# A change to a kernel

A Trainium2 kernel in raw Bass. Each change is traced through the code before it is run; then its result is given, and at the end why.

## The inputs

From the reference program:

~~~python
D_MODEL = 2048
BATCH = 1
SEQ = 256
DEPTH = 1
D_MIX = D_MODEL
D_FOURIER = D_MIX // 2
N_FOURIER_GROUPS = 4
FOURIER_GROUP = D_FOURIER // N_FOURIER_GROUPS
D_MLSTM = D_MIX - D_FOURIER
N_MLSTM_HEADS = 4
HEAD_V = D_MLSTM // N_MLSTM_HEADS
HEAD_QK = HEAD_V // 2
D_QK = N_MLSTM_HEADS * HEAD_QK
N_GATES = 4 * N_MLSTM_HEADS
D_IN = D_FOURIER + 2 * D_QK + 2 * D_MLSTM + N_GATES
CHUNK = 64
D_FF = 5632
CONV_W = 3
N_MOD = 6
EPS = 1e-6
M_INIT = -1e30
SSM_WIDTH = 1024
SSM_GROUP = 16
SSM_GROUPS = SSM_WIDTH // SSM_GROUP
SSM_STATE = 64
DT_MIN = 1e-3
DT_MAX = 1e-1
N_HEADS = 16
N_KV = 4
HEADS_PER_KV = N_HEADS // N_KV
HEAD_DIM = 64
CMP_LEN = 32
CMP_STRIDE = 16
CMP_HID = 256
SEL_BLOCK = 64
N_SEL = 16
WINDOW = 512
Q_BLOCK = 128
SEL_FORCE = 1e4
NEG_INF = -1e30
N_BUCKETS = 32
MAX_DIST = 1024
Q_COLS = N_HEADS * HEAD_DIM
KV_COLS = N_KV * HEAD_DIM
NSA_GATE_COLS = 3 * N_HEADS
IN_COLS = SSM_WIDTH + Q_COLS + 6 * KV_COLS + NSA_GATE_COLS + 2 * D_MODEL
def setup_inputs(seed=0):
    out = dict(first_inputs(seed))
    for name, value in second_inputs(seed + 1).items():
        if name != "x":
            out[name + "_2"] = value
    return out
def setup_inputs(seed=0):
    import zlib
    import numpy as np
    out = dict(_drawn_inputs(seed))
    spreads = {}
    factors = {'norm1_w': 6.776,
     'mlstm_norm_w': 8.0,
     'norm2_w': 7.417,
     'b_conv': 7.484,
     'ssm_a_re_2': 200.0,
     'cmp_pos_2': 6.415,
     'ffn2_post_g_2': 3.473,
     'ssm_a_im_2': 31.44,
     'ssm_log_dt_2': 33.72,
     'ssm_b_re_2': 43.624,
     'ssm_b_im_2': 43.52,
     'ssm_c_re_2': 43.784,
     'ssm_c_im_2': 43.64}
    for name, (base, spread) in spreads.items():
        noise = np.random.default_rng([zlib.crc32(name.encode()), seed]).standard_normal(out[name].shape)
        drawn = base * np.exp(spread * noise) if base else spread * noise
        out[name] = jnp.asarray(drawn.astype(out[name].dtype))
    for name, factor in factors.items():
        out[name] = (out[name] * factor).astype(out[name].dtype)
    return out
~~~

## The kernel

This version passes the check below. Parts that the changes do not touch are left out, as marked.

~~~python
import math
from contextlib import ExitStack
import numpy as np
import concourse.bass as bass
from concourse import mybir
F32 = mybir.dt.float32
F32R = mybir.dt.float32r
ACT = mybir.ActivationFunctionType
ALU = mybir.AluOpType
AX = mybir.AxisListType
ds = bass.ds
P = 128
T = 256
MT = T // P
D = 2048
KC = D // P
FF = 5632
FC = FF // P
# ... lines 19 to 22 left out
HALF = 1024
ADA = 32
# ... lines 25 to 28 left out
NH, NKV, DH = 16, 4, 64
# ... lines 30 to 34 left out
class Steps:
    def __init__(self, eng, sem):
        self.eng, self.sem, self.n = eng, sem, 0
    def then(self, ins):
        self.n += 1
        ins.then_inc(self.sem, 1)
        self.eng.wait_ge(self.sem, self.n)
def stream_plan():
    order = [("in_tiles", 16, 16), ("in_rows", 16, 16), ("ada2", KC, 0), ("out1", 16, 16)]
    def ffn(n):
        for part, (_, chunks) in enumerate(PARTS):
# ... lines 46 to 49 left out
    order += [("in2", 28, 28), ("gg", 32, 32), ("mix", 20, 16), ("wo", 8, 8), ("out2", 16, 16)]
    ffn(2)
    plan, unit, split = {"ada": (0, 0, ADA)}, ADA, 0
    for name, n, n_split in order:
        plan[name] = (unit, split, n)
        unit += n
        split += n_split
    return plan
# ... lines 58 to 61 left out
def build(nc, I, out):
    plan = stream_plan()
# ... lines 64 to 69 left out
        at = here[0] if at is None else at
# ... lines 71 to 76 left out
    XT = here[0]
    xt_hi = sb("xt_hi", KC * T, F32R)
    xt_lo = sb("xt_lo", KC * T, F32R)
    XN = here[0]
    x_nat = sb("x_nat", MT * D)
    OV = here[0]
    hid_hi = sb("hid_hi", 24 * T, F32R)
    hid_lo = sb("hid_lo", 24 * T, F32R)
    FN = here[0]
    f_nat = sb("f_nat", MT * D)
    RB = here[0]
# ... lines 88 to 91 left out
    scale_cols = sb("scale_cols", 2 * KC)
    csilu = sb("csilu", KC)
# ... lines 94 to 116 left out
    wg_raw = sb("wg_raw", KC * 48)
    wg_hi = sb("wg_hi", KC * 16, F32R, at=FN)
    wg_lo = sb("wg_lo", KC * 16, F32R, at=FN + 3072)
# ... lines 120 to 139 left out
    strips = sb("strips", NH * T, at=FN)
    ps_hi = sb("ps_hi", 8 * T, F32R, at=XN)
    ps_lo = sb("ps_lo", 8 * T, F32R, at=XN + 8192)
    sg_a = sb("sg_a", KC * T, at=XT)
    sg_b = sb("sg_b", KC * T, at=XT + 16384)
    sg_out = sb("sg_out", 4 * T, at=TT + 4096)
    glu_x = sb("glu_x", 2 * 512, at=OV)
    po_hi = sb("po_hi", 8 * T, F32R, at=RB)
    po_lo = sb("po_lo", 8 * T, F32R, at=TT)
    wg2_hi = sb("wg2_hi", KC * 48, F32R, at=XN + 5120)
    wg2_lo = sb("wg2_lo", KC * 48, F32R, at=XN + 13312)
# ... lines 151 to 159 left out
    biasc = sb("biasc", 2 * 240, at=RB + 6144)
    oh_rev = sb("oh_rev", 384, at=FN, parts=33)
    oh_fwd = sb("oh_fwd", 512, at=FN + 1536, parts=33)
    rev_sb = sb("rev_sb", 384, at=FN + 3584, parts=16)
# ... lines 164 to 188 left out
    ps = ctx.enter_context(nc.psum_tensor("ps", [P, 8 * 512], F32))
    gates_dram = nc.dram_tensor("gates_scratch", [2, D], F32).ap()
    rev_dram = nc.dram_tensor("rev_scratch", [16, P, 384], F32).ap()
    bias_dram = nc.dram_tensor("bias_scratch", [P, 480], F32).ap()
    x_dram = nc.dram_tensor("x_scratch", [P, MT * D], F32).ap()
    sg_dram = nc.dram_tensor("sg_scratch", [2 * KC, P, T], F32).ap()
# ... lines 195 to 198 left out
    split_used = sem("split_used")
# ... lines 200 to 203 left out
    names = """const_in tab_in tab_ready tab_turned cols_made c_in c_turned csilu_made mod_made x_in
# ... lines 205 to 211 left out
        swapped vt_made vn_copied oh_in rev_made rev_copied rev_out strips_in biasc_made
        biasc_copied small_in pos_made pos_copied raw_made hn_gelu ht_made ht_copied kv_made
# ... lines 214 to 216 left out
        ang_made cos_made bu_made scan_made back_made y_made y_sum y_hi y_lo
        cc_made rot_made xs_made sg_in glu_a glu_e glu_r wo_sum wo_hi mixed_made
        """.split()
    S = {n: sem(n) for n in names}
    sg_sent = [sem(f"sg_sent{s}") for s in range(4)]
# ... lines 222 to 227 left out
    def bank(b, a=0, n=512, parts=P):
        return ps[0:parts, b * 512 + a:b * 512 + a + n]
# ... lines 230 to 235 left out
    C_CONV = (P, 2 * P, 3 * P)
# ... lines 237 to 245 left out
    def _(sp):
        def load(name, body_units, n_iter, fetch):
            first, split, _ = plan[name]
            def body(i, fresh):
                for u in range(body_units):
# ... lines 251 to 260 left out
                    elif name == "out1" and fresh and u < SLOTS:
                        sp.wait_ge(S["late_acc"], 64 + 2 * (KC - SLOTS + u + 1))
# ... lines 263 to 273 left out
            elif n_iter > start:
                with sp.Fori(start, n_iter) as i:
# ... lines 276 to 284 left out
        def pairs(ws, offs, f0):
            views = [w.rearrange("(k p) n -> p k n", p=P) for w in ws]
            return lambda i, u: [(slot(u % SLOTS).rearrange("p (k n) -> p k n", n=P),
                                  views[u % 2][:, :, ds(i * 2 * P + (offs[u % 2] + (f0 + u // 2) * P), P)])]
        def load_ffn(n):
            f = ffn_w[n]
            for part, (f0, chunks) in enumerate(PARTS):
                load(f"up{n}{part}", 4, chunks // 2, pairs(f["up"], f["off"], f0))
                per_half = chunks // 2
# ... lines 294 to 301 left out
        load("ada2", KC, 1, lambda i, u: [(slot(u % SLOTS), ada[u][:, 4 * D:5 * D])])
# ... lines 303 to 306 left out
        load("gg", 4, 8, tiles(I["w_in_2"], GA_IN2))
# ... lines 308 to 311 left out
        mix_split = plan["mix"][1]
        for x, w in enumerate(("cmp_k_w1_2", "cmp_v_w1_2")):
# ... lines 314 to 331 left out
        for u in range(8):
            sp.wait_ge(split_made, plan["wo"][1] + u - SLOTS + 1)
# ... lines 334 to 341 left out
    def _(pool):
        link = Steps(pool, pool_step)
# ... lines 344 to 367 left out
        for g in range(2):
            last = pool.tensor_copy(tab[32:64, 5, 64 * g:64 * g + 64],
                                    hval[32:64, g:g + 1].to_broadcast([32, 64]))
# ... lines 371 to 392 left out
        def spread_row(src, at=0):
# ... lines 394 to 420 left out
        for c in range(2):
            for k in range(2):
                pool.dma_start(w2[:, c * P + k * DH:c * P + (k + 1) * DH], I["cmp_k_w2_2"][c * P:(c + 1) * P, :]).then_inc(S["small_in"], 16)
        pool.dma_start(w2[:, 2 * P:3 * P].rearrange("p (c n) -> p c n", n=DH),
                       I["cmp_v_w2_2"].rearrange("(c p) n -> p c n", p=P)).then_inc(S["small_in"], 16)
        for k in range(2):
            pool.dma_start(pos2[:, k * DH:(k + 1) * DH], I["cmp_pos_2"]).then_inc(S["small_in"], 16)
        pool.wait_ge(S["norm_turned"], 24)
        pool.dma_start(oh_rev[:, :], I["k_oh_rev"]).then_inc(S["oh_in"], 16)
        pool.dma_start(oh_fwd[:, :], I["k_oh_fwd"]).then_inc(S["oh_in"], 16)
# ... lines 431 to 438 stand in the diff
            pool.dma_start(bc[:, v * 512:(v + 1) * 512].rearrange("p (j c) -> p j c", c=16),
                           I[n].rearrange("(j g) p c -> (g p) j c", g=2)).then_inc(S["s5_in"], 16)
        def load_c(half):
            for v, n in enumerate(("ssm_c_re_2", "ssm_c_im_2")):
# ... lines 443 to 465 left out
        for pr in range(16):
            at = slice(pr % 2 * 512, (pr % 2 + 1) * 512)
            pool.wait_ge(S["scan_made"], pr + 1)
            if pr:
                pool.wait_ge(S["y_made"], pr)
            part = [backs[:, k * 512:(k + 1) * 512] for k in range(4)]
            for k, (w, z) in enumerate(((cosine, z_r), (sine, z_i), (cosine, z_i), (sine, z_r))):
# ... lines 473 to 476 left out
            pool.tensor_tensor(part[2], part[2], part[3], ALU.add).then_inc(S["xs_made"], 1)
            if pr % 2 and pr <= 11:
                pool.wait_ge(S["xs_made"], pr + 1)
                spread_b((pr + 3) // 2)
# ... lines 481 to 497 stand in the diff
        spread_row(I["mix_post_g_2"][0])
        spread_row(I["ffn2_post_g_2"][0])
    rows_index = {n: r for r, n in enumerate(["in_rows", "out1", "down00", "down01", "down10", "down11",
                                              "out2", "down20", "down21"])}
    def rows_cols(half, m, n=0, width=HALF, swapped=False):
        at = m * HALF + n * 512
# ... lines 504 to 525 left out
    def up_phase(eng, split, s2, s3, s1, chunks, split_down, pending=nothing, norm_rest=nothing, unroll=False,
                 middle=None):
# ... lines 528 to 530 left out
                norm_rest()
            if u == 1:
                pending()
        up_body_order(0, first_split, s2, s3, s1)
        if unroll:
# ... lines 536 to 546 stand in the diff
        s3(last, 0)
        split_down(0)
        s1(last + 1, 1)
        split_down(1)
        s2(last + 1, 1)
# ... lines 552 to 559 left out
    def take4(dve, link, q):
# ... lines 561 to 563 left out
        link.then(dve.reciprocal(rs, rs))
        gate = g_nat[:, :].rearrange("p (m h b) -> p h m b", h=NH, b=3)[:, h0:h0 + 4, :, 1 + br]
        link.then(dve.tensor_tensor(rs.rearrange("p (h m) -> p h m", m=2), rs.rearrange("p (h m) -> p h m", m=2),
                                    gate, ALU.mult))
        part = hval[:, :].rearrange("p (x d) -> p x d", d=DH)
        dve.tensor_tensor(part, bank(4 + q % 2).rearrange("p (x d) -> p x d", d=DH),
                          rs.unsqueeze(2).to_broadcast([P, 8, DH]), ALU.mult).then_inc(S["av_taken"], 1)
        dve.wait_ge(S["av_taken"], q + 1)
        dst = o_nat[:, :].rearrange("p (m h d) -> p h m d", m=2, d=DH)[:, h0:h0 + 4]
        dve.tensor_tensor(dst, dst, hval[:, :].rearrange("p (h m d) -> p h m d", m=2, d=DH), ALU.add).then_inc(S["o_added"], 1)
        dve.wait_ge(S["o_added"], q + 1)
    def half_done(eng, name, half):
        eng.wait_ge(split_used, plan[name][1] + plan[name][2] // 2 * (half + 1) + 2)
# ... lines 577 to 583 left out
    def gate_rows(pe, n, b, wg):
        for k in range(KC):
# ... lines 586 to 588 left out
            last = pe.matmul(bank(b, 0, T, n), wl, chunk(xt_hi, k), start=False, stop=k == KC - 1)
# ... lines 590 to 599 left out
    def _(act):
        link = Steps(act, act_step)
        act.sem_inc(S["tile_copied"], 4)
        def split(name, per_body, i, u):
            first, before, _ = plan[name]
            earlier = first // SLOTS
            act.wait_ge(landed[u % SLOTS], (earlier + u // SLOTS + 1 + i * (per_body // SLOTS)) * 16)
            act.wait_ge(split_used, before + u + 1 + i * per_body)
            act.activation(w_hi[:, u % 2 * UNIT:(u % 2 + 1) * UNIT], slot(u % SLOTS), ACT.Copy).then_inc(hi_made, 1)
        def split_glu(g):
            first, before, _ = plan["mix"]
            at = mix_place(g)
            act.wait_ge(landed[at % SLOTS], (first // SLOTS + at // SLOTS + 1) * 16)
            act.wait_ge(split_used, before + g + 1)
            act.activation(w_hi[:, g % 2 * UNIT:(g % 2 + 1) * UNIT], slot(at % SLOTS), ACT.Copy).then_inc(hi_made, 1)
        def squares(e, src, k):
# ... lines 616 to 620 left out
            if PIECES[e] == 4:
                half, m = divmod(k, 2)
                part, to = src[:, m * D + half * HALF:m * D + (half + 1) * HALF], ps[:, 0:HALF]
            else:
                part, to = src[:, k * D:(k + 1) * D], ps[:, 2048:4096]
            act.activation(to, part, ACT.Square, accum_out=stats[:, k:k + 1]).then_inc(S["norm_ssq"], 1)
# ... lines 627 to 629 left out
        def square_sum(e, src, first=0):
            for k in range(first, PIECES[e]):
                squares(e, src, k)
            root(e)
        def second_tile(n, e):
            act.wait_ge(S["norm_rs"], e + 1)
            act.activation(f_nat[:, D:2 * D], x_nat[:, D:2 * D], ACT.Copy, scale=stats[:, 9:10]).then_inc(S["norm_xhat"], 1)
        def norm_begin(e, n, first=0):
            square_sum(e, x_nat, first)
# ... lines 639 to 644 left out
        def ffn(n, e_post):
            conv = ffn_w[n]["conv"]
            for part, (f0, chunks) in enumerate(PARTS):
                name, q0 = f"up{n}{part}", n * FC + f0
                before, pb = plan[name][1], PAIR_BANK[part]
                def split_down(u):
                    split(f"down{n}{part}", chunks, 0, u)
                def e1(j, s):
                    act.wait_ge(split_used, 2 * j + (before + 4))
                    if conv:
                        act.activation(conv_a[:, s * T:(s + 1) * T], bank(pb + s, 0, T), ACT.Identity,
                                       scale=cols[:, ds(j + (C_CONV[1] + f0), 1)],
                                       bias=cols[:, ds(j + (C_CB + f0), 1)])
                        act.activation(conv_v[:, s * T:(s + 1) * T], bank(pb + s, T, T), ACT.Identity,
                                       scale=cols[:, ds(j + (C_CONV[1] + FC + f0), 1)],
# ... lines 660 to 674 left out
                up_phase(act, lambda i, u: split(name, 4, i, u), e2 if conv else e3,
                         e3 if conv else nothing, e1, chunks, split_down,
                         norm_rest=(lambda: norm_split(NORM_OF[n])) if part == 0 else nothing)
                for u in range(2, chunks):
                    split_down(u)
                    if part and u == chunks // 2 + (3 if n else 7):
# ... lines 681 to 685 left out
        act.activation(csilu[:, :], bank(4, 0, KC), ACT.Silu).then_inc(S["csilu_made"], 1)
# ... lines 687 to 700 left out
        with act.Fori(1, 4) as i:
# ... lines 702 to 721 left out
        act.activation(wg_hi[:, 0:KC * 16].rearrange("p (k n) -> p k n", n=16),
# ... lines 723 to 732 left out
        act.activation(crow[:, :], crow[:, :], ACT.Exp, scale=-1.0).then_inc(S["f_act"], 1)
# ... lines 734 to 746 left out
        act.activation(ecols[:, 16:32], ecols[:, 16:32], ACT.Exp, scale=-1.0).then_inc(S["f_act"], 1)
        for h in range(HEADS1):
            act.wait_ge(S["arg_made"], h + 1)
            act.activation(ex1[h % 2][:, :], ex1[h % 2][:, :], ACT.Exp).then_inc(S["exp_made"], 1)
# ... lines 751 to 777 left out
        def waves(pr):
# ... lines 779 to 782 left out
            link.then(act.activation(sine[:, at], trig[:, :], ACT.Sin, scale=6.283185))
            link.then(act.activation(trig[:, :], trig[:, :], ACT.Abs))
            act.activation(cosine[:, at], trig[:, :], ACT.Sin, scale=-6.283185,
# ... lines 786 to 796 left out
        def tile_out(t):
            act.wait_ge(split_used, plan["in2"][1] + t + 3)
            src = bank(TILE_BANK[t % 3], 0, T)
            if t < 28:
                last = act.activation(chunk(pt2, t), src, ACT.Copy, scale=DH ** -0.5 if 8 <= t < 16 else 1.0)
            else:
                if t >= 32:
                    act.wait_ge(sg_sent[t % 4], 16 * ((t - 28) // 4))
                last = act.activation(chunk(sg_out, t % 4), src, ACT.Sigmoid)
            last.then_inc(S["tile_copied"], 1)
        def send_gate(t):
            act.wait_ge(S["tile_copied"], 20 + t + 1)
            act.dma_start(sg_dram[t - 28], chunk(sg_out, t % 4)).then_inc(sg_sent[t % 4], 16)
        for t in range(60):
            if t < 28:
                split("in2", 0, 0, t)
            else:
                split("gg", 0, 0, t - 28)
# ... lines 815 to 824 left out
            elif t == 2:
                act.wait_ge(S["wg_split"], 2)
                act.activation(pc(0), cols[:, C_LDT:C_LDT + ST], ACT.Exp).then_inc(S["p_act"], 1)
            elif t == 4:
                act.wait_ge(S["p_dve"], 1)
                act.activation(pc(4), pc(2), ACT.Exp).then_inc(S["p_act"], 1)
                act.wait_ge(S["p_dve"], 2)
                act.activation(pc(6), pc(5), ACT.Sin, scale=6.283185)
                link.then(act.activation(pc(7), pc(5), ACT.Sin, scale=3.1415925))
                act.activation(pc(7), pc(7), ACT.Square, scale=math.sqrt(2)).then_inc(S["p_act"], 1)
# ... lines 835 to 852 left out
            act.wait_ge(S["vt_made"], br + 1)
            act.activation(v_nat[:, br * 512:(br + 1) * 512], bank(4 + br), ACT.Copy).then_inc(S["vn_copied"], 1)
        send_gate(58)
        split_glu(0)
        tile_out(59)
# ... lines 858 to 868 stand in the diff
                for s in range(4):
                    act.wait_ge(sg_sent[s], 16 * 8)
            act.activation(hid_n[:, x * T:(x + 1) * T], bank(4 + x, 0, T, 60),
                           ACT.Gelu_apprx_tanh).then_inc(S["hn_gelu"], 1)
# ... lines 873 to 897 stand in the diff
                act.wait_ge(S["sc_max"], i + 1)
                for m in range(MT):
                    at = slice(i % 2 * 384 + m * P, i % 2 * 384 + (m + 1) * P + m * P)
                    last = act.activation(soft[:, at], soft[:, at], ACT.Exp,
                                          bias=sm[:, 64 + 2 * i + m:65 + 2 * i + m],
                                          accum_out=sm[:, 128 + 2 * i + m:129 + 2 * i + m])
                last.then_inc(S["sc_exp"], 1)
            if i:
                j = i - 1
                act.wait_ge(S["pt_turned"], j + 1)
                act.activation(turned[:, j % 2 * 384:(j % 2 + 1) * 384], bank(2 + j % 2, 0, 384),
                               ACT.Copy).then_inc(S["pt_copied"], 1)
# ... lines 910 to 922 stand in the diff
                           ACT.Copy).then_inc(S["wo_hi"], 1)
        for w in range(2, 8):
            split("wo", 0, 0, w)
            mixed_hi(w - 2)
        for u in range(16):
# ... lines 928 to 938 left out
    def _(dve):
        link = Steps(dve, dve_step)
        dve.sem_inc(S["hid_made"], 2)
        dve.sem_inc(S["pair_d1"], 2)
        def split(name, per_body, i, u):
            before = plan[name][1]
# ... lines 945 to 948 left out
        def split_glu(g):
            dve.wait_ge(hi_made, plan["mix"][1] + g + 1)
# ... lines 951 to 955 left out
        def inverse_rms(e):
            dve.wait_ge(S["norm_ssq"], pieces_before(e + 1))
            total = stats[:, 0:2]
            if PIECES[e] == 4:
                total = stats[:, 4:6]
                link.then(dve.tensor_tensor(total, stats[:, 0:2], stats[:, 2:4], ALU.add))
            dve.tensor_scalar(stats[:, 4:6], total, 1.0 / D, EPS, ALU.mult, ALU.add).then_inc(S["norm_var"], 1)
            dve.wait_ge(S["norm_std"], e + 1)
            dve.reciprocal(stats[:, 8:10], stats[:, 6:8]).then_inc(S["norm_rs"], 1)
# ... lines 965 to 968 left out
        def norm_finish(n, scale, shift):
            for g in range(9):
                if g < 8:
# ... lines 972 to 974 left out
                    for k in range(2):
# ... lines 976 to 978 left out
                        if shift is None:
                            last = dve.tensor_scalar(dst, src, scale[:, c:c + 1], None, ALU.mult)
                        else:
                            last = dve.tensor_scalar(dst, src, scale[:, c:c + 1],
                                                     shift[:, c:c + 1], ALU.mult, ALU.add)
# ... lines 984 to 987 left out
                    rest(xt_lo[:, at], turn[:, (g - 1) % 2 * 512:((g - 1) % 2 + 1) * 512], xt_hi[:, at],
                         S["norm_done"])
        def ffn(n, finish, norm_rest):
            conv = ffn_w[n]["conv"]
# ... lines 992 to 998 stand in the diff
                        last = dve.tensor_copy(dst, rows_cols(half, m, swapped=True))
                    else:
                        last = dve.tensor_tensor(dst, dst, rows_cols(half, m), ALU.add)
                        if n:
# ... lines 1003 to 1009 left out
            for part, (f0, chunks) in enumerate(PARTS):
                name, q0 = f"up{n}{part}", n * FC + f0
                pb = PAIR_BANK[part]
                def split_down(u):
                    split(f"down{n}{part}", chunks, 0, u)
                def d1(j, s):
# ... lines 1016 to 1021 left out
                    for t, o in ((conv_a, 0), (conv_v, FC)):
                        a = bank(pb + s, 0 if o == 0 else T, T)
                        dve.scalar_tensor_tensor(
                            out=t[:, s * T + 1:(s + 1) * T], in0=a[:, 0:T - 1],
                            scalar=cols[:, ds(j + (C_CONV[0] + o + f0), 1)],
                            in1=t[:, s * T + 1:(s + 1) * T], op0=ALU.mult, op1=ALU.add).then_inc(S["conv_step"], 1)
                    dve.wait_ge(S["conv_step"], 2 * j + (2 * q0 + 2))
                    for t, o in ((conv_a, 0), (conv_v, FC)):
                        a = bank(pb + s, 0 if o == 0 else T, T)
                        last = dve.scalar_tensor_tensor(
                            out=t[:, s * T:(s + 1) * T - 1], in0=a[:, 1:T],
                            scalar=cols[:, ds(j + (C_CONV[2] + o + f0), 1)],
                            in1=t[:, s * T:(s + 1) * T - 1], op0=ALU.mult, op1=ALU.add)
# ... lines 1035 to 1045 left out
                def take_bias():
                    dve.wait_ge(S["rev_made"], 1)
                    dve.tensor_copy(rev_sb[:, :], bank(2, 0, 384, 16))
# ... lines 1049 to 1058 left out
                up_phase(dve, split_up, d2 if conv else d3,
                         d3 if conv else nothing, d1, chunks, split_down,
                         pending=pending if part else nothing,
                         norm_rest=nothing if part else norm_rest, unroll=gating,
                         middle=take_bias if n == 1 and part == 0 else None)
                for u in range(2, chunks):
                    split_down(u)
                    if u == chunks // 2 + 1:
                        take(part, 0)
                    if part and u == chunks // 2 + 5:
# ... lines 1069 to 1071 left out
        def weigh(dst, src, k):
            if k == 0:
                return dve.tensor_scalar(dst, src, csilu[:, 0:1], None, ALU.mult)
            return dve.scalar_tensor_tensor(out=dst, in0=src, scalar=csilu[:, k:k + 1], in1=dst,
                                            op0=ALU.mult, op1=ALU.add)
        def ada(u):
            dve.wait_ge(landed[u % SLOTS], 16 * (u // SLOTS + 1))
            for h in range(2):
                n = 2 * u + h
                if u % KC:
                    dve.wait_ge(S["ada_acc"], n - 1)
                weigh(acc1[:, u // KC * D + h * HALF:u // KC * D + (h + 1) * HALF],
                      stage[:, u % SLOTS * UNIT + h * HALF:u % SLOTS * UNIT + (h + 1) * HALF],
                      u % KC).then_inc(S["ada_acc"], 1)
        def late(first, count):
            for n in range(first, first + count):
# ... lines 1088 to 1091 left out
                elif n < 96:
                    src = stage[:, k % SLOTS * UNIT + h * HALF:k % SLOTS * UNIT + (h + 1) * HALF]
                    dve.wait_ge(landed[k % SLOTS], 16 * ((plan["ada2"][0] + k) // SLOTS + 1))
# ... lines 1095 to 1104 left out
        def take_mod(b, src):
            dve.wait_ge(S["mod_turned"], b + 1)
            dve.tensor_tensor(mod[:, 16 * b:16 * b + 16], src, cols[:, C_ADA + 16 * b:C_ADA + 16 * b + 16],
                              ALU.add).then_inc(S["mod_made"], 1)
        def scale_of(b):
            dve.wait_ge(S["mod_made"], 2 + 3 * b)
            link.then(dve.scalar_tensor_tensor(out=scale_cols[:, b * KC:(b + 1) * KC],
                                               in0=mod[:, 16 + 48 * b:32 + 48 * b], scalar=1.0,
                                               in1=cols[:, C_N1 + KC * b:C_N1 + KC * (b + 1)],
                                               op0=ALU.add, op1=ALU.mult))
        dve.wait_ge(S["csilu_made"], 1)
        for u in range(KC):
            ada(u)
        norm_scale(0)
        for u in range(KC, KC + 8):
            ada(u)
        dve.wait_ge(S["tab_turned"], 1)
        for t, q in enumerate(TABLE_ROWS):
# ... lines 1123 to 1125 left out
        for u in range(KC + 8, ADA):
# ... lines 1127 to 1132 left out
        norm_finish(0, scale_cols[:, 0:KC], mod[:, 0:16])
# ... lines 1134 to 1144 left out
        dve.tensor_tensor(wg_lo[:, 0:KC * 16].rearrange("p (k n) -> p k n", n=16),
                          wg_raw[:, :].rearrange("p (k n) -> p k n", n=48)[:, :, 0:16],
                          wg_hi[:, 0:KC * 16].bitcast(F32).rearrange("p (k n) -> p k n", n=16),
# ... lines 1148 to 1154 left out
        for k in range(4):
            last = dve.tensor_scalar(grow[:, k * T:(k + 1) * T], ps[0:4, 1024 + k * T:1024 + (k + 1) * T],
                                     bgate[0:4, k:k + 1], None, ALU.add)
# ... lines 1158 to 1163 left out
        dve.tensor_scalar(crow[:, :], crow[:, :], 1.0, None, ALU.add).then_inc(S["f_dve"], 1)
        dve.wait_ge(S["f_act"], 2)
        link.then(dve.scalar_tensor_tensor(out=two(lfrow[:, :]), in0=fgates, scalar=0.0,
                                           in1=two(crow[:, :]), op0=ALU.min, op1=ALU.subtract))
# ... lines 1168 to 1170 left out
        for d in range(2):
            last = dve.tensor_tensor_scan(way(rows1, 2 + d, d), ones1[:, :], way(lfrow, d, d), 0.0,
                                          ALU.mult, ALU.add)
# ... lines 1174 to 1179 left out
        dve.tensor_tensor(rows1[:, 512:1024], rows1[:, 512:1024], rows1[:, 1024:1536],
                          ALU.add).then_inc(S["f_dve"], 1)
# ... lines 1182 to 1195 left out
        def exponents(h):
# ... lines 1197 to 1199 left out
            for d in range(2):
                for s in range(2):
                    x = 2 * d + s
                    last = dve.scalar_tensor_tensor(
                        out=ex1[h % 2][:, x * T:(x + 1) * T], in0=mask1[:, x * T:(x + 1) * T],
                        scalar=ecols[:, x * 4 + h:x * 4 + h + 1], in1=bank(3, d * T, T),
                        op0=ALU.add, op1=ALU.subtract)
            last.then_inc(S["arg_made"], 1)
        exponents(0)
        for h in range(HEADS1):
# ... lines 1210 to 1238 left out
            link.then(dve.reciprocal(dinv, dcols[:, h * 8 + 4:h * 8 + 8]))
# ... lines 1240 to 1243 left out
            for m in range(MT):
                dst = h_nat[:, m * 1024 + h * 256:m * 1024 + (h + 1) * 256]
                last = dve.scalar_tensor_tensor(out=dst, in0=bank(NUM[2 + m], 0, 256),
                                                scalar=dinv[:, 2 + m:3 + m],
                                                in1=dst, op0=ALU.mult, op1=ALU.add)
# ... lines 1249 to 1255 left out
        dve.tensor_scalar(stats[:, 8:16], stats[:, 8:16], 1.0 / DV, EPS, ALU.mult, ALU.add).then_inc(S["h_var"], 1)
        dve.wait_ge(S["h_std"], 1)
        link.then(dve.reciprocal(stats[:, 24:32], stats[:, 16:24]))
# ... lines 1259 to 1279 left out
        def take_out1(half):
# ... lines 1281 to 1288 left out
            for m in range(MT):
                dve.tensor_tensor(x_nat[:, at[m]], x_nat[:, at[m]], f_nat[:, at[m]],
                                  ALU.add).then_inc(S["piece_made"], 1)
# ... lines 1292 to 1301 left out
        def finish0(half):
# ... lines 1303 to 1311 left out
            for m in range(MT):
                dve.tensor_tensor(x_nat[:, at[m]], x_nat[:, at[m]], f_nat[:, at[m]],
                                  ALU.add).then_inc(S["piece_made"], 1)
# ... lines 1315 to 1317 left out
        ffn(0, finish0, lambda: norm_finish(1, scale_cols[:, KC:2 * KC], mod[:, 48:64]))
# ... lines 1319 to 1327 left out
        def post_norm(e, n_rows, weight, half):
# ... lines 1329 to 1341 left out
            for m in range(MT):
                at = slice(m * D, (m + 1) * D)
                last = dve.scalar_tensor_tensor(out=x_nat[:, at], in0=f_nat[:, at], scalar=stats[:, 10 + m:11 + m],
                                                in1=x_nat[:, at], op0=ALU.mult, op1=ALU.add).then_inc(S["piece_made"], 1)
# ... lines 1346 to 1348 left out
        ffn(1, lambda half: post_norm(4, 5, 0.5, half), lambda: norm_finish(2, cols[:, C_F1:C_F1 + KC], None))
# ... lines 1350 to 1353 left out
        def rates():
# ... lines 1355 to 1364 left out
            tt(pc(8), pc(8), pc(9), ALU.add)
            link.then(dve.tensor_scalar(pc(10), pc(3), 1 / TWO_PI, ROUND, ALU.mult, ALU.add))
            link.then(dve.tensor_scalar(pc(10), pc(10), ROUND, None, ALU.subtract))
            for c in (c1, c2, c3):
                link.then(dve.scalar_tensor_tensor(out=pc(3), in0=pc(10), scalar=-c, in1=pc(3), op0=ALU.mult, op1=ALU.add))
            link.then(dve.tensor_scalar(pc(5), pc(3), 1 / TWO_PI, 0.5, ALU.mult, ALU.min))
            dve.tensor_scalar(pc(5), pc(5), -0.5, None, ALU.max).then_inc(S["p_dve"], 1)
            dve.reciprocal(pc(9), pc(8))
        def drives():
            dve.wait_ge(S["p_act"], 3)
            link.then(dve.tensor_scalar(pc(7), pc(7), -1.0, 1.0, ALU.mult, ALU.add))
            tt(pc(6), pc(6), pc(4), ALU.mult)
            link.then(tt(pc(7), pc(7), pc(4), ALU.mult))
            link.then(dve.tensor_scalar(pc(7), pc(7), -1.0, None, ALU.add))
# ... lines 1379 to 1382 left out
            tt(pc(10), pc(10), pc(11), ALU.add)
# ... lines 1384 to 1386 left out
        def angle(pr):
            if pr:
                dve.wait_ge(S["cos_made"], pr)
            for e in range(2):
                last = dve.tensor_scalar(trig[:, e * T:(e + 1) * T], trow[:, :],
                                         pc(5)[:, 2 * pr + e:2 * pr + e + 1], ROUND, ALU.mult, ALU.add)
# ... lines 1393 to 1400 left out
        def make_c(c):
            dve.wait_ge(S["cc_made"], c + 1)
            if c:
                dve.wait_ge(S["y_made"], 2 * c)
            cr, ci = bank(5, 0, P), bank(5, P, P)
            f = [pc(14 + v)[:, 4 * c:4 * c + 4].unsqueeze(2).to_broadcast([P, 4, 32]) for v in range(2)]
# ... lines 1407 to 1412 left out
            link.then(tt(t[2], t[2], t[3], ALU.add))
            for k, (a, sign) in enumerate(((t[0], 1.0), (t[2], -1.0))):
# ... lines 1415 to 1431 left out
        def scans(pr):
            dve.wait_ge(S["rot_made"], pr + 1)
            tt(rot_r[:, :], rot_r[:, :], z_r[:, :], ALU.add)
            link.then(tt(rot_i[:, :], rot_i[:, :], z_i[:, :], ALU.subtract))
            for src, dst in ((rot_r, z_r), (rot_i, z_i)):
                for e in range(2):
                    j = 2 * pr + e
                    last = dve.tensor_tensor_scan(dst[:, e * T:(e + 1) * T], pc(4)[:, j:j + 1].to_broadcast([P, T]),
                                                  src[:, e * T:(e + 1) * T], 0.0, ALU.mult, ALU.add)
            last.then_inc(S["scan_made"], 1)
        def sum_y(c):
            dve.wait_ge(S["y_made"], 2 * c + 2)
            if c >= 2:
                dve.wait_ge(S["y_lo"], c - 1)
            dve.scalar_tensor_tensor(out=hval[:, c % 2 * T:(c % 2 + 1) * T], in0=chunk(pt2, c),
                                     scalar=cols[:, C_SD + c:C_SD + c + 1], in1=bank(7, 0, T),
                                     op0=ALU.mult, op1=ALU.add).then_inc(S["y_sum"], 1)
# ... lines 1449 to 1455 left out
        def blocks(x):
            raw = (raw_k, raw_v)[x]
            for g in range(NKV):
# ... lines 1459 to 1461 left out
                for two in range(2):
                    dst = raw[two * 64:two * 64 + 64, :].rearrange("p (l c) -> p l c", c=60)
                    for lh in range(2):
                        last = dve.tensor_tensor(
                            dst[:, 8 * lh:8 * lh + 8, 15 * g:15 * g + 15], tok[:, two, :, lh:lh + 15],
                            pos[:, two, 8 * lh:8 * lh + 8].unsqueeze(2).to_broadcast([64, 8, 15]), ALU.add)
            last.then_inc(S["raw_made"], 1)
        for t in range(60):
            if t < 28:
                split("in2", 0, 0, t)
            else:
                split("gg", 0, 0, t - 28)
            if t == 0:
                norm_finish(3, cols[:, C_MP:C_MP + KC], None)
# ... lines 1476 to 1510 left out
                        rest_y((s - 3) // 2)
        blocks(0)
        sum_y(7)
        blocks(1)
# ... lines 1515 to 1531 stand in the diff
        split_glu(0)
        split_glu(1)
        glu_first(0)
        split_glu(2)
        split_glu(3)
# ... lines 1537 to 1548 left out
        dve.wait_ge(S["small_in"], 16 * (N_SMALL + 1))
        for m in range(MT):
            v = cmp_s[:, m * 240:(m + 1) * 240].rearrange("p (h i) -> p h i", i=15)
            mx = sm[:, m * 16:(m + 1) * 16]
            wide = lambda a: a.unsqueeze(2).to_broadcast([P, NH, NCMP])
            dve.wait_ge(S["cs_made"], m + 1)
            for odd in range(2):
                last = dve.tensor_tensor(
                    v.rearrange("p (a two) i -> p two a i", two=2)[:, odd],
                    bank((4, 2)[odd] + m, 0, 120).rearrange("p (h i) -> p h i", i=15),
                    biasc[:, m * 240:(m + 1) * 240].rearrange("p (i h two) -> p two h i", h=8, two=2)[:, odd], ALU.add)
# ... lines 1560 to 1562 left out
        for m in range(MT):
# ... lines 1564 to 1566 left out
            link.then(dve.tensor_reduce(rs, v, AX.X, ALU.add))
            link.then(dve.reciprocal(rs, rs))
# ... lines 1569 to 1584 left out
        for i in range(2 * NH + 3):
            if i < 2 * NH:
                h = i % NH
# ... lines 1588 to 1590 left out
                for m in range(MT):
                    at = i % 2 * 384 + m * P
                    n = (m + 1) * P
                    last = dve.tensor_tensor_reduce(soft[:, at:at + n], bank(i % 2, m * P, n),
                                                    strips[:, h * T + T - n:(h + 1) * T], 1.0, -3e38, ALU.add,
# ... lines 1596 to 1610 left out
            rest(po_lo[:, at], bank(g), po_hi[:, at], S["on_lo"])
        split("wo", 0, 0, 0)
        glu_first(7)
        split("wo", 0, 0, 1)
        glu_rest(7)
# ... lines 1616 to 1621 stand in the diff
        def mixed_lo(w):
            dve.wait_ge(S["wo_hi"], w + 1)
            at = slice(w * 512, (w + 1) * 512)
            rest(hid_lo[:, at], sg_a[:, at], hid_hi[:, at], S["mixed_made"])
        for w in range(2, 8):
# ... lines 1627 to 1651 left out
        ffn(2, lambda half: post_norm(8, 7, 0.5, half), lambda: norm_finish(4, cols[:, C_F2:C_F2 + KC], None))
    @block.tensor
    def _(pe):
        pe.sem_inc(split_used, 2)
        def tile_unit(name, per_body, i, u, dst, xh=xt_hi, xl=xt_lo, k0=0, n=KC, w0=0, waits=True, done=True,
                      norm_index=None, start=True, stop=True):
            if waits:
                pe.wait_ge(split_made, plan[name][1] + u + 1 + i * per_body)
# ... lines 1660 to 1667 left out
            if done:
                last.then_inc(split_used, 1)
            return last
        def pair_tile(split_index, tile, dst, xh, xl, b):
# ... lines 1672 to 1678 left out
            if tile:
                last.then_inc(split_used, 1)
        def rows_half(name, per_half, half, u0, split0, xh=xt_hi, xl=xt_lo, swapped=False, hid_base=None,
                      units=None, ready=None):
            for c in units or range(per_half):
# ... lines 1684 to 1702 left out
                last.then_inc(split_used, 1)
        def rows_phase(name, per_half, xh=xt_hi, xl=xt_lo, swapped=False, hid_base=None, ready=None):
# ... lines 1705 to 1707 left out
            before = plan[name][1]
            if per_half % 2 == 0:
                with pe.Fori(0, 2) as half:
# ... lines 1711 to 1734 left out
        def ffn(n):
            for part, (f0, chunks) in enumerate(PARTS):
# ... lines 1737 to 1743 left out
                def pairs(first, end):
                    with pe.Fori(first, end) as i:
                        for s in range(2):
                            pe.wait_ge(S["pair_d1"], q0 + 1 + s + 2 * i)
                            for v in range(2):
# ... lines 1749 to 1757 stand in the diff
                    pe.wait_ge(S["mod_made"], 6)
                rows_phase(f"down{n}{part}", chunks // 2, hid_hi, hid_lo, part == 0, q0 + 2)
        pe.wait_ge(S["c_in"], 32)
        pe.transpose(bank(4, 0, KC), conv_a[0:16, 0:P], ident[0:16, 0:16]).then_inc(S["c_turned"], 1)
        pe.wait_ge(S["tab_ready"], 1)
        pe.wait_ge(S["norm_xhat"], 2)
        for t, q in enumerate(TABLE_ROWS):
# ... lines 1765 to 1769 left out
        def fold(acc, b, at):
            for j in range(KC):
# ... lines 1772 to 1778 left out
        with pe.Fori(0, 4) as i:
# ... lines 1780 to 1783 left out
        at_rows1 = plan["in_rows"][1]
# ... lines 1785 to 1865 left out
        at_out1 = plan["out1"][1]
# ... lines 1867 to 1911 left out
        def read(pr):
# ... lines 1913 to 1927 left out
            last.then_inc(S["y_made"], 1)
        for t in range(60):
# ... lines 1930 to 1932 left out
            else:
                tile_unit("gg", 0, 0, t - 28, bank(TILE_BANK[t % 3], 0, T))
            if t == 1:
                pe.wait_ge(S["small_in"], 16 * N_SMALL)
# ... lines 1937 to 1965 left out
        mix = plan["mix"][1]
        def compress(x):
# ... lines 1968 to 1970 left out
            for u in range(2):
                pe.wait_ge(landed[u], 16 * (plan["mix"][0] // SLOTS + x + 1))
# ... lines 1973 to 1978 left out
        def glu_tile(g, tile):
            if tile == 0:
# ... lines 1981 to 1985 left out
                else:
                    pe.wait_ge(S["glu_e" if g % 2 else "glu_a"], g // 2)
            pair_tile(mix + g, tile, bank(6 + g % 2, tile * T, T), ps_hi, ps_lo, g % 2)
# ... lines 1989 to 2014 left out
        for m in range(MT):
            for h in range(NH):
# ... lines 2017 to 2056 left out
        for i in range(2 * NH + 2):
            if i < 2 * NH:
                br, h = i // NH, i % NH
# ... lines 2060 to 2072 left out
            if 1 <= i <= 2 * NH:
# ... lines 2074 to 2081 left out
            if i >= 2:
                j = i - 2
                br, h = j // NH, j % NH
# ... lines 2085 to 2107 left out
        for w in range(8):
            if w == 2:
                pe.wait_ge(S["glu_a"], 8)
            elif w == 3:
                pe.wait_ge(S["glu_e"], 8)
            elif w >= 4:
                pe.wait_ge(S["wo_sum"], w - 3)
            for tile in range(2):
                pair_tile(plan["wo"][1] + w, tile, bank(4 + w % 4, tile * T, T), po_hi, po_lo, w % 2)
# ... lines 2117 to 2169 left out
def declare(nc, arrays):
    I = {}
    for name, a in arrays.items():
        I[name] = nc.dram_tensor(f"in_{name}", a.shape, mybir.dt.from_np(a.dtype), kind="ExternalInput").ap()
        if name in _LAYERED:
            I[name] = I[name][0]
    return I, nc.dram_tensor("out_x", (1, T, D), F32, kind="ExternalOutput").ap()
# ... lines 2177 to 2185 left out
~~~

## The check

Each version is built for the chip and then run in the instruction-level simulator with its race detector on. The run must end, and the outputs must be finite and agree with the reference within bounds. A version can fail by a data race, a semaphore race, a deadlock, NaN or inf, wrong values, a read of memory that it has not written, or a refusal by the build. The simulator fills memory that was never written with NaN and refuses most reads of bytes that still belong to an earlier tile. The race detector takes semaphore waits and drains, with what follows from them, as order. Queue order serves between TensorE's matmuls and transposes, except in the row-tile case below; on another engine it does not order a compute instruction's write after an earlier compute instruction's read, whatever the distance. It also counts as data races, when nothing orders them, two engines on one PSUM bank and 32-partition quadrant, reads included; two matmuls from different row tiles of one tiling mode into one bank and quadrant; and two Pool instructions in which different Q7 cores both read or both write the same 16 partitions, the cores being counted from each operand's start partition. A wait on an engine's compute instruction covers its earlier compute instructions. Most reads of SBUF or PSUM bytes last written under another tensor's name are refused, padding included.

## Change 1, to the kernel above

~~~diff
--- before.py
+++ after.py
@@ -431,8 +431,10 @@
         pool.dma_start(relb[0:32, :], I["rel_bias_2"]).then_inc(S["oh_in"], 16)
         pool.dma_start(live[:, :], I["k_live"]).then_inc(S["oh_in"], 16)
         pool.wait_ge(S["rev_copied"], 1)
-        pool.dma_start(rev_dram, rev_sb[:, :].unsqueeze(1).to_broadcast([16, P, 384])).then_inc(S["rev_out"], 16)
         pool.dma_start(bias_dram, bias_sb[:, :]).then_inc(S["rev_out"], 16)
+        for h in range(NH):
+            pool.wait_ge(split_used, plan["up10"][1] + 22 + 2 * h)
+            pool.dma_start(rev_dram[h:h + 1], rev_sb[h:h + 1, :].unsqueeze(1).to_broadcast([1, P, 384])).then_inc(S["rev_out"], 16)
         pool.wait_ge(S["x_made"], 4)
         pool.dma_start(x_dram, x_nat[:, :]).then_inc(S["to_dram"], 16)
         for v, n in enumerate(("ssm_b_re_2", "ssm_b_im_2")):
@@ -481,17 +483,24 @@
             if pr == 5:
                 pool.wait_ge(S["cc_made"], 4)
                 load_c(1)
+        pool.wait_ge(S["y_made"], 16)
+        pool.dma_start(biasc[:, :], bias_dram).then_inc(S["small_in"], 16)
+        def return_gates(to, first, count, at):
+            pool.dma_start(to[:, at * T:(at + count) * T].rearrange("p (k n) -> p k n", n=T),
+                           sg_dram[first:first + count].rearrange("k p n -> p k n")).then_inc(S["sg_in"], 16)
+        pool.wait_ge(split_used, plan["gg"][1] + 34)
+        for s in range(4):
+            pool.wait_ge(sg_sent[s], 16 * 8)
+        return_gates(sg_a, 0, 4, 0)
+        pool.wait_ge(split_used, plan["mix"][1] + 4)
         pool.wait_ge(S["cw_made"], 8)
         pool.dma_start(strips[:, :].rearrange("p (h x) -> p h x", h=NH),
                        bass.AP(rev_dram.tensor, 127, [[383, P], [P * 384, NH], [1, T]])).then_inc(S["strips_in"], 16)
-        pool.wait_ge(split_used, plan["gg"][1] + 34)
-        for s in range(4):
-            pool.wait_ge(sg_sent[s], 16 * 8)
-        for v, to in enumerate((sg_a, sg_b)):
-            pool.dma_start(to[:, :].rearrange("p (k n) -> p k n", n=T),
-                           sg_dram[v * KC:(v + 1) * KC].rearrange("k p n -> p k n")).then_inc(S["sg_in"], 16)
-        pool.wait_ge(S["y_made"], 16)
-        pool.dma_start(biasc[:, :], bias_dram).then_inc(S["small_in"], 16)
+        pool.wait_ge(S["glu_a"], 1)
+        return_gates(sg_a, 4, 12, 4)
+        pool.wait_ge(split_used, plan["mix"][1] + 9)
+        pool.wait_ge(S["glu_a"], 3)
+        return_gates(sg_b, KC, KC, 0)
         pool.wait_ge(split_used, plan["mix"][1] + 18)
         pool.dma_start(x_nat[:, :], x_dram).then_inc(S["x_in"], 16)
         pool.wait_ge(split_used, plan["wo"][1] + 10)
@@ -536,11 +545,11 @@
             for i in range(1, chunks // 2):
                 up_body_order(i, lambda u: split(i, u), s2, s3, s1)
         else:
-            with eng.Fori(1, 6 if middle else chunks // 2) as i:
+            with eng.Fori(1, 4 if middle else chunks // 2) as i:
                 up_body_order(i, lambda u: split(i, u), s2, s3, s1)
             if middle:
                 middle()
-                with eng.Fori(6, chunks // 2) as i:
+                with eng.Fori(4, chunks // 2) as i:
                     up_body_order(i, lambda u: split(i, u), s2, s3, s1)
         last = chunks - 2
         s2(last, 0)
@@ -858,11 +867,11 @@
         split_glu(1)
         send_gate(59)
         mix = plan["mix"][1]
-        def glu_exp(p):
+        def glu_tanh(p):
             act.wait_ge(split_used, mix + 2 * p + 4)
             if p >= 2:
                 act.wait_ge(S["glu_r"], p - 1)
-            act.activation(glu_x[:, p % 2 * 512:(p % 2 + 1) * 512], bank(7), ACT.Exp, scale=-1.0).then_inc(S["glu_e"], 1)
+            act.activation(glu_x[:, p % 2 * 512:(p % 2 + 1) * 512], bank(7), ACT.Tanh, scale=0.5).then_inc(S["glu_e"], 1)
         def hidden(x):
             act.wait_ge(direct_used, 2 * x + 2)
             if x == 0:
@@ -873,25 +882,25 @@
         hidden(0)
         split_glu(2)
         split_glu(3)
-        glu_exp(0)
+        glu_tanh(0)
         hidden(1)
         split_glu(4)
         split_glu(5)
-        glu_exp(1)
+        glu_tanh(1)
         split_glu(6)
         for m in range(MT):
             act.wait_ge(S["cs_max"], m + 1)
             act.activation(cmp_s[:, m * 240:(m + 1) * 240], cmp_s[:, m * 240:(m + 1) * 240],
                            ACT.Exp).then_inc(S["cs_exp"], 1)
         split_glu(7)
-        glu_exp(2)
+        glu_tanh(2)
         for x in range(8):
             act.wait_ge(S["ct_made"], x + 1)
             act.activation(cmp_t[:, x % 2 * 512:(x % 2 + 1) * 512], bank(x % 2, 0, 512, 15),
                            ACT.Copy).then_inc(S["ct_copied"], 1)
             if x == 3:
                 split_glu(8)
-        glu_exp(3)
+        glu_tanh(3)
         split_glu(9)
         for i in range(2 * NH + 1):
             if i < 2 * NH:
@@ -910,13 +919,13 @@
             if i in (8, 12, 16, 20, 24, 28):
                 split_glu(8 + i // 4)
             if i in (12, 20, 28):
-                glu_exp((i + 20) // 8)
+                glu_tanh((i + 20) // 8)
         for g in range(4):
             act.wait_ge(S["on_turned"], g + 1)
             act.activation(po_hi[:, g * 512:(g + 1) * 512], bank(g), ACT.Copy).then_inc(S["on_hi"], 1)
         split("wo", 0, 0, 0)
         split("wo", 0, 0, 1)
-        glu_exp(7)
+        glu_tanh(7)
         def mixed_hi(w):
             act.wait_ge(S["wo_sum"], w + 1)
             act.activation(hid_hi[:, w * 512:(w + 1) * 512], sg_a[:, w * 512:(w + 1) * 512],
@@ -992,7 +1001,7 @@
             def take(part, half):
                 half_done(dve, f"down{n}{part}", half)
                 if n == 1:
-                    dve.wait_ge(S["rev_out"], 32)
+                    dve.wait_ge(S["rev_out"], 16 * (NH + 1))
                 for m in range(MT):
                     dst = f_nat[:, m * D + half * HALF:m * D + (half + 1) * HALF]
                     if part == 0:
@@ -1515,17 +1524,17 @@
         rest_y(7)
         def glu_first(p):
             dve.wait_ge(split_used, plan["mix"][1] + 2 * p + 3)
-            if p == 0:
-                dve.wait_ge(S["sg_in"], 32)
+            if p in (0, 2):
+                dve.wait_ge(S["sg_in"], 16 if p == 0 else 32)
             part = sg_a[:, p * 512:(p + 1) * 512]
-            dve.tensor_tensor(part, bank(6), part, ALU.mult).then_inc(S["glu_a"], 1)
+            dve.scalar_tensor_tensor(out=part, in0=bank(6), scalar=0.5, in1=part,
+                                     op0=ALU.mult, op1=ALU.mult).then_inc(S["glu_a"], 1)
         def glu_rest(p):
             part, x = sg_a[:, p * 512:(p + 1) * 512], glu_x[:, p % 2 * 512:(p % 2 + 1) * 512]
             dve.wait_ge(S["glu_e"], p + 1)
-            link.then(dve.tensor_scalar(x, x, 1.0, None, ALU.add))
-            link.then(dve.reciprocal(x, x))
             dve.wait_ge(S["glu_a"], p + 1)
-            dve.tensor_tensor(part, part, x, ALU.mult).then_inc(S["glu_r"], 1)
+            dve.scalar_tensor_tensor(out=part, in0=x, scalar=1.0, in1=part,
+                                     op0=ALU.add, op1=ALU.mult).then_inc(S["glu_r"], 1)
         def turned_hidden(x):
             dve.wait_ge(S["ht_made"], x + 1)
             dve.tensor_copy(hid_t[:, x * 120:(x + 1) * 120], bank(x, 0, 120)).then_inc(S["ht_copied"], 1)
@@ -1616,6 +1625,8 @@
         def mixed_sum(w):
             part, b = sg_b[:, w * 512:(w + 1) * 512], sg_a[:, w * 512:(w + 1) * 512]
             dve.wait_ge(split_used, plan["wo"][1] + w + 3)
+            if w == 0:
+                dve.wait_ge(S["sg_in"], 48)
             link.then(dve.tensor_tensor(part, bank(4 + w % 4), part, ALU.mult))
             dve.wait_ge(S["glu_r"], w + 1)
             dve.tensor_tensor(b, b, part, ALU.add).then_inc(S["wo_sum"], 1)
@@ -1749,9 +1760,9 @@
                                 tile_unit(name, 4, i, 2 * s + v, bank(PAIR_BANK[part] + s, v * T, T),
                                           norm_index=None if part or s or v else NORM_OF[n])
                 if n == 1 and part == 0:
-                    pairs(0, 4)
+                    pairs(0, 3)
                     bias_rows()
-                    pairs(4, chunks // 2)
+                    pairs(3, chunks // 2)
                 else:
                     pairs(0, chunks // 2)
                 if n == 0 and part:
~~~

### Trace

1. Inventory.
- Pool, early: the one `rev_dram` DMA becomes 16 row DMAs, each behind `split_used`. `bias_dram` goes first. `rev_out` totals 16·17 = 272.
- Pool, tail: `biasc` moves ahead, the gate return splits into three DMAs on `sg_in`, and strips sit between them.
- `up_phase`: the DVE middle moves from body 6 to body 4.
- ACT: `glu_exp` becomes `glu_tanh`, buffer `glu_x`, bank 7.
- DVE: `take` waits for 272. `glu_first` and `glu_rest` are rewritten. `mixed_sum(0)` waits for `sg_in` 48.
- PE: `bias_rows` moves from after trip 3 to after trip 2.

2. Row DMAs, shapes. `rev_sb[h:h+1, :].unsqueeze(1).to_broadcast([1, P, 384])` is [1,128,384], and `rev_dram[h:h+1]` is [1,128,384]. They match. The sixteen rows cover the tensor, and each destination element is named once.

3. Can the Pool waits be met before DVE needs them? With split base B for up10, the wait for h=0 is B+22, h=8 is B+38 and h=15 is B+52. PE starts `split_used` at 2. `PARTS` is not printed; `hid_hi` holds 24 chunks, so assume 24 chunks, 48 units: the end of up10 gives B+50, and two down units give B+52. `take(0, 0)` comes at split 13 and first waits in `half_done` for down+12+2 = B+62. That is beyond B+52, so Pool is released first. With 20 chunks `half_done` is B+52, which is equal and still enough. Nothing Pool holds back in this span is shown to feed PE. No cycle.

4. Is `rev_sb` overwritten while its rows are read? It lies at FN+3584, inside `f_nat`. The printed writer is `take`, after `dve.wait_ge(S["rev_out"], 16 * (NH + 1))`. Seventeen DMAs of 16 give exactly 272, so only full completion passes. The Trainium skill's DMA page warns that with several DMAs in flight on one semaphore an intermediate count does not tell which bytes have landed; this wait uses the full total. The later read of `rev_dram` by strips follows Pool's `x_made` wait, which descends from those DVE takes.

5. Source readiness. Both DMA kinds sit behind `rev_copied` 1, before and after. Swapping their order changes no wait.

6. Moved middle, for deadlock. PE runs `pairs(0, 3)`, `bias_rows()`, `pairs(3, ...)`. Its last trip before the bias, i=2, s=1, waits for `pair_d1` q0+6. DVE starts that semaphore at 2, so d1 through j=3 of this part is enough. The tail of `up_phase` leaves only `s1(last + 1, 1)` after the bodies, so body i ends with d1 at j=2i; bodies 1 to 3 supply j up to 6, and d1(4) comes no later than body 2. DVE in body 3 wants pair 6, which is PE trip 3, after `bias_rows`. Could `bias_rows` be waiting for DVE's `take_bias`? Its body is left out. In the earlier version DVE needed PE trips 4 and 5 before its middle while PE ran the bias after trip 3, so such a wait would have hung there. The new lead is one trip instead of two, and the same dependency direction holds.

7. Banks of the moved bias. `take_bias` reads bank 2 after `rev_made` 1. Could norm work still be reading that bank? `norm_rest()` stands in the first body's splitting on ACT and DVE, and PE trip 2 waits for later `split_made` values, which cover DVE's earlier instructions and, through `hi_made`, ACT's. Later down matmuls wait for splits issued after the middle. Other `bias_rows` banks are unseen.

8. `biasc` moved. It now waits only for `y_made` 16, without `gg`+34. Does anything live at RB+6144..8064 until gg ends? The overlays at RB are mostly left out. `y_made` 16 ends every PE read of the scans, hence also implies the `cw` work. DVE's wait for `16 * (N_SMALL + 1)` remains; the first N_SMALL were already waited for by PE at t=1, before y 16. No printed user conflicts.

9. First gate return. `return_gates(sg_a, 0, 4, 0)` writes XT..XT+4096, after gg+34 (all 32 gg units, start value 2) and after each `sg_sent` reaches 128, which is 8 sends of 16. So `xt_hi` reads are finished and the DRAM bytes have landed. Each p uses 512 floats, two chunks: p=0 and p=1 use chunks 0 to 3, covered by `sg_in` 16.

10. Second and third returns. Chunks 4 to 15 follow `glu_a` 1. DVE raised that after waiting for `sg_in` 16, so the second DMA's increments cannot satisfy the wait for 16. p=2 starts at chunk 4 and waits for 32. The third follows `glu_a` 3, which is `glu_first(2)`, past its wait for 32. `mixed_sum(0)` waits for 48, all three. No semaphore race. `sg_b` has no earlier printed reader.

11. Could the Pool tail hang? mix+4 means units 0 and 1 used; DVE prints splits 0 and 1 before `glu_first(0)`, whose gate was already sent. Strips need `cw_made` 8, already implied. `glu_a` 1 needs `sg_in` 16. mix+9 means seven units; the last, g=6, waits on PE for `glu_a` 3, which needs `sg_in` 32, issued before. `x_nat` stays behind mix+18. Strips do not hang on a later gate return. Closed.

12. Arithmetic. sigmoid(b) = 0.5·(1 + tanh(b/2)). `glu_first` forms 0.5·a·gate, ACT forms tanh(0.5·b), and `glu_rest` computes (x + 1)·part. The product equals the old one. Tanh has a tight table budget per the Trainium skill's ScalarE page.

13. Legality and local order. `glu_first` has one PSUM tensor and one SBUF tensor; `glu_rest` has two SBUF tensors from partition 0. The removed `link.then` waits protected the chain on x only. The remaining instruction reads x after `glu_e` p+1 and part after `glu_a` p+1. ACT reuses an x half only after `glu_r` p-1. PE rewrites bank 6 after `glu_a`, and bank 7 after `glu_e`. `link` counts at trace time, so fewer steps stay consistent.

14. Weighing. No fault is found in printed lines. The riskiest new access is the late DMA into `sg_a` chunks 4 to 15 beside running glu work; `glu_a` 1 and the wait for `sg_in` 32 at p=2 close it. What stays open is the unseen body of `bias_rows` and the RB overlays under the earlier `biasc`. The forecast is a pass.

Verdict before the run: it passes the check (chance of passing: 85 in 100).

### Result

The version passed the check. It also gave the right result on a Trainium2 chip.

## Why change 1 passed

A near version failed with a semaphore race:

~~~text
SemaphoreRace: Pool (I-1903) increments semaphore 244:sg_in from 16 to 32 and is not ordered after DVE (I-7285)'s wait for it >= 16, which can be met by Pool (I-1899) (incremented it to 16) and also by this update: on hardware the wait may pass after either.
~~~

From that version to this one:

~~~diff
--- before.py
+++ after.py
@@ -497,6 +497,8 @@
         pool.dma_start(strips[:, :].rearrange("p (h x) -> p h x", h=NH),
                        bass.AP(rev_dram.tensor, 127, [[383, P], [P * 384, NH], [1, T]])).then_inc(S["strips_in"], 16)
+        pool.wait_ge(S["glu_a"], 1)
         return_gates(sg_a, 4, 12, 4)
         pool.wait_ge(split_used, plan["mix"][1] + 9)
+        pool.wait_ge(S["glu_a"], 3)
         return_gates(sg_b, KC, KC, 0)
         pool.wait_ge(split_used, plan["mix"][1] + 18)
~~~

The weak place is `sg_in`, which now carries three DMAs of 16 with intermediate waits. Before the change, DVE waited only for 32, the full total of two DMAs. Now `glu_first(0)` waits for 16, `glu_first(2)` for 32 and `mixed_sum(0)` for 48. Each wait is sound only if the next DMA's increments are ordered after that wait, or after the increments that the wait counts.

Pool's `pool.wait_ge(S["glu_a"], 1)` stands before `return_gates(sg_a, 4, 12, 4)`. DVE raises `glu_a` to 1 in `glu_first(0)`, after its wait for 16. Without that line only the waits for `plan["mix"][1] + 4` and `cw_made` 8 stand between the first return and this one: two mix units used and earlier work done, which says nothing about DVE's wait. The near version lacked it, and the message names exactly this case: Pool takes `sg_in` from 16 to 32, not ordered after DVE's wait for >= 16.

`pool.wait_ge(S["glu_a"], 3)` does the same for the third DMA against the wait for 32. 48 is the final total, so nothing later can blur it.

The rule is the message's, and the Trainium skill's DMA page gives the chip's reason: engines finish independently, so a later DMA's early increments can fill the count of an earlier one.

The trace in hindsight. The forecast was right. Step 10 decided it: it orders the second DMA behind `glu_a` 1, after the wait for 16, and the third behind `glu_a` 3, after the wait for 32. The near version's message confirms the first of these. Step 9 gives the chunk ranges and step 11 excludes a cycle.

Steps 3, 6, 7 and 8 leaned partly on left-out text: `PARTS`, the body of `bias_rows` and the overlays at RB. The pass settles these for the simulator, and the correct chip result shows no harm in that run. Removing only the `glu_a` 3 wait was not run.

To carry over. When one DMA transfer is split into several on one semaphore with a wait at each partial total, check that each later DMA is issued only after something that follows the wait for the earlier total, or that follows the increments which make up that total.
